# A change to a kernel

A Trainium2 kernel in raw Bass for eight cores. Each change is traced through the code before it is run; then its result is given, and at the end why.

## The inputs

From the reference program:

~~~python
D_MODEL = 1024
BATCH = 8
SEQ = 2048
DEPTH = 1
DEC_BATCH = 128
DEC_SEQ = 1
PAST_LEN = 16384
ATTN_HEADS = 8
ATTN_KV_HEADS = 2
ATTN_HEAD_DIM = 64
WINDOW = 128
ATTN_BLOCK = 128
REL_BUCKETS = 32
REL_MAX_DIST = 128
RET_HEADS = 4
RET_DK = 128
RET_DV = 128
RET_CHUNK = 128
ROPE_BASE = 10000.0
D_FF = 2816
LN_EPS = 1e-5
GN_EPS = 1e-6
ALPHA = (2.0 * DEPTH) ** 0.25
BETA = (8.0 * DEPTH) ** -0.25
ATTN_Q = ATTN_HEADS * ATTN_HEAD_DIM
ATTN_KV = ATTN_KV_HEADS * ATTN_HEAD_DIM
RET_QK = RET_HEADS * RET_DK
RET_V = RET_HEADS * RET_DV
IN_COLS = ATTN_Q + 2 * ATTN_KV + 2 * RET_QK + 2 * RET_V + 2 * D_MODEL
def setup_inputs(seed: int = 0) -> dict:
    key = jax.random.key(seed)
    ks = jax.random.split(key, 24)
    f32 = jnp.float32
    def nrm(k, shape, scale):
        return jax.random.normal(k, shape, f32) * scale
    return {
        "x_prompt": nrm(ks[0], (BATCH, SEQ, D_MODEL), 1.0),
        "x_sample": nrm(ks[1], (DEC_BATCH, DEC_SEQ, D_MODEL), 1.0),
        "cache_k_win": nrm(ks[2], (DEPTH, DEC_BATCH, WINDOW, ATTN_KV_HEADS, ATTN_HEAD_DIM), 1.0),
        "cache_v_win": nrm(ks[3], (DEPTH, DEC_BATCH, WINDOW, ATTN_KV_HEADS, ATTN_HEAD_DIM), 1.0),
        "state_ret": nrm(ks[4], (DEPTH, DEC_BATCH, RET_HEADS, RET_DK, RET_DV), 0.3),
        "rel_bias": nrm(ks[5], (REL_BUCKETS, ATTN_HEADS), 0.5),
        "w_in": nrm(ks[6], (DEPTH, D_MODEL, IN_COLS), D_MODEL ** -0.5),
        "attn_sinks": nrm(ks[7], (DEPTH, ATTN_HEADS), 0.5),
        "w_attn_out": nrm(ks[8], (DEPTH, ATTN_Q, D_MODEL), BETA * ATTN_Q ** -0.5),
        "w_ret_out": nrm(ks[9], (DEPTH, RET_V, D_MODEL), BETA * RET_V ** -0.5),
        "w_o": nrm(ks[10], (DEPTH, D_MODEL, D_MODEL), BETA * D_MODEL ** -0.5),
        "ffn1_w_up": nrm(ks[11], (DEPTH, D_MODEL, 2 * D_FF), D_MODEL ** -0.5),
        "ffn1_w_down": nrm(ks[12], (DEPTH, D_FF, D_MODEL), BETA * D_FF ** -0.5),
        "ffn2_w_up": nrm(ks[13], (DEPTH, D_MODEL, 2 * D_FF), D_MODEL ** -0.5),
        "ffn2_w_down": nrm(ks[14], (DEPTH, D_FF, D_MODEL), BETA * D_FF ** -0.5),
        "ln1_g": 1.0 + nrm(ks[15], (DEPTH, D_MODEL), 0.01),
        "ln1_b": nrm(ks[16], (DEPTH, D_MODEL), 0.01),
        "ln2_g": 1.0 + nrm(ks[17], (DEPTH, D_MODEL), 0.01),
        "ln2_b": nrm(ks[18], (DEPTH, D_MODEL), 0.01),
        "ln3_g": 1.0 + nrm(ks[19], (DEPTH, D_MODEL), 0.01),
        "ln3_b": nrm(ks[20], (DEPTH, D_MODEL), 0.01),
    }
~~~

## The kernel

This version passes the check below. Parts that the changes do not touch are left out, as marked.

~~~python
import numpy as np
from contextlib import ExitStack
import concourse.bass as bass
import concourse.mybir as mybir
from concourse.bass_utils import run_bass_kernel_spmd
F32 = mybir.dt.float32
BF16 = mybir.dt.bfloat16
AF = mybir.ActivationFunctionType
ALU = mybir.AluOpType
AX = mybir.AxisListType
NCORES = 8
D = 1024
SEQ = 2048
DFF = 2816
NJ = DFF // 128
NP2 = NJ // 2
NW = 6
NS = 16
SMP = 8
NCOL = 16 + 8 * 128
PAST = 16384
ALPHA = 2.0 ** 0.25
LNC = 0.5 / ALPHA
LNE = 1e-5 / (ALPHA * ALPHA)
# ... lines 25 to 28 left out
GAMMAS = [1.0 - 2.0 ** (-5.0 - h) for h in range(4)]
# ... lines 30 to 77 left out
        self.bank = {}
# ... lines 79 to 89 left out
def place(t):
    return (NS, 0) if t == SMP else (128, 16 + 128 * t)
def tiles_of(blk, st):
    return [SMP] * ((blk, st) in ((0, "f1"), (1, "m"), (1, "f2"))) + [0, 1, 2, 3, 4, 5, 6, 7]
def groups_of(blk, st):
    return [(0, 272, [SMP, 0, 1]) if SMP in tiles_of(blk, st) else (16, 256, [0, 1]), (272, 384, [2, 3, 4]), (656, 384, [5, 6, 7])]
def group_with(t):
    return 0 if t in (SMP, 0, 1) else (1 if t < 5 else 2)
FF = ("f1", "f2")
def up_units(blk, which):
    if (blk, which) == (0, 0):
        first = [(0, 0), (1, 0), (0, 1), (1, 1), (2, 0), (2, 1), (0, 2), (1, 2), (2, 2)]
# ... lines 102 to 108 stand in the diff
def slot_of(which, j):
    return (j + 3 * which) % NW
def ln_list():
    out = []
    for blk in range(2):
        out += [(blk, st, t) for st in ("f1", "m", "f2") for t in tiles_of(blk, st)]
    return out
LNS = ln_list()
LN_AT = {k: i for i, k in enumerate(LNS)}
def lo_of(blk, t):
    return 128 if blk == 0 and t == 0 else 0
# ... lines 120 to 127 stand in the diff
    def din(name, shape):
        return nc.dram_tensor(name, list(shape), F32, kind="ExternalInput").ap()
# ... lines 130 to 163 left out
    with ExitStack() as es:
# ... lines 165 to 169 left out
        def mark(name, *key):
            return sem(name), C.tick(name, *key)
        def landed(name, *key):
            return sem(name), C.tick(name, *key, by=16)
        def done(name, *key):
            return sem(name), C.upto(name, *key)
        ps = es.enter_context(nc.psum_tensor("ps", [128, 8, 512], F32))
# ... lines 177 to 190 left out
        A = Region(SB_BASE, SB_END)
        hTg = [A.alloc([128, 8, n], BF16, "hT") for col, n, tl in groups_of(0, "f1")]
        lg_t = A.alloc([128, D], F32, "lg")
        lb_t = A.alloc([128, D], F32, "lb")
        hx = [A.alloc([128, D], F32, "hx") for _ in range(3)]
# ... lines 196 to 209 left out
        stL = [A.alloc([128, 2, 6], F32, "stL") for _ in range(2)]
        mvL = [A.alloc([128, 8], F32, "mvL") for _ in range(2)]
# ... lines 212 to 218 left out
        qkT32 = A.alloc([128, 8, NS], F32, "qkT32")
        oTs = A.alloc([128, 4, NS], F32, "oTs")
        orTs = A.alloc([128, 8, NS], BF16, "orTs")
        gxS = A.alloc([128, 4, 128], F32, "gxS")
# ... lines 223 to 237 left out
        R = Region(a0, b0)
# ... lines 239 to 243 left out
        qs = [R.alloc([128, 4, 128], F32, "qs") for _ in range(2)]
        tB = R.alloc([128, 4, 128], F32, "tB")
        qaT = R.alloc([128, 2, 4, 384], BF16, "qaT")
        R = Region(b0, u0)
# ... lines 248 to 251 left out
        gx = [R.alloc([128, 4, 128], F32, "gx") for _ in range(2)]
# ... lines 253 to 259 left out
        R = Region(b0 + 34816, u0)
        qsS = [R.alloc([128, 4, 128], F32, "qsS") for _ in range(2)]
# ... lines 262 to 266 left out
        vr32 = at(s0, [128, 512], F32, "vr32")
# ... lines 268 to 271 left out
        R = Region(c0_, s0)
        Sp = [R.alloc([128, 4, 128], F32, "Sp") for _ in range(6)]
        vbc = [R.alloc([128, 4, 128], F32, "vbc") for _ in range(6)]
# ... lines 275 to 282 left out
        def heads(buf, P=128):
            return buf[0:P].rearrange("p h d -> p (h d)")
        def bank2(b, P):
            return ps[0:P, b:b + 2, :].rearrange("p a b -> p (a b)")
        def quads(b, P=128, n=128):
# ... lines 288 to 292 left out
        def hT(kc, col, n):
            g = 0 if col < 272 else (1 if col < 656 else 2)
            o = col - (0, 272, 656)[g]
            return hTg[g][:, kc, o:o + n]
# ... lines 297 to 300 left out
        def _(e):
            held = {}
            turn = {}
            ALL = (0, 1, 2, 3, 4, 5, 6, 7)
# ... lines 305 to 308 left out
            def take(key, freed, banks=ALL):
                i = turn.get(banks, 0)
                turn[banks] = i + 1
                b = banks[i % len(banks)]
                if b in held:
                    e.wait_ge(*done(*held[b]))
                held[b] = freed
                C.bank[key] = b
                return b
# ... lines 318 to 322 left out
            def tr_hT(n):
                t = LNS[n][2]
                P, col = place(t)
# ... lines 326 to 330 left out
            def up_unit(blk, which, u):
                j, g = up_units(blk, which)[u]
                col, n, tl = groups_of(blk, FF[which])[g]
# ... lines 334 to 340 left out
            def down(blk, which, t):
                P, col = place(t)
                n = LN_AT[(blk, FF[which], t)]
                us = [u for u, (j, g) in enumerate(up_units(blk, which)) if g == group_with(t)]
                e.wait_ge(*done("act", blk, which, us[-1]))
                if t == SMP:
                    b = take(("ln", n), ("ln_res", n))
                    for j in range(NJ):
                        for c in range(4):
                            ins = e.matmul(ps[32 * c:32 * c + NS, b, 0:256], lhsT=actT[:, j, 0:NS], rhs=wdn[:, j, c * 256:(c + 1) * 256],
                                           start=(j == 0), stop=(j == NJ - 1))
                    ins.then_inc(*mark("ln_in", n))
                    return
                b = take_pair(("ln", n), ("ln_res", n))
                for dh in range(2):
# ... lines 356 to 361 stand in the diff
                e.wait_ge(*done("d_wqa" if c < 4 else "d_wkv", blk))
                if c == 0:
                    e.wait_ge(*done("hT", LN_AT[(blk, "f1", tl[-1])]))
                b = take(("qk", blk, g, c), ("qk_ev", blk, g, c), SEVEN)
                for kc in range(8):
                    wq = wqa[:, kc, c * 128:(c + 1) * 128] if c < 4 else wkv[:, kc, 0:128]
                    ins = e.matmul(ps[:, b, 0:n], lhsT=wq, rhs=hT(kc, col, n), start=(kc == 0), stop=(kc == 7))
                ins.then_inc(*mark("qk", blk, g, c))
            def project(blk, t, name, w, lo, n, freed):
                P, col = place(t)
                e.wait_ge(*done("d_" + w, blk))
# ... lines 373 to 378 stand in the diff
            def p_qr(blk, t):
                project(blk, t, "qr", "wqr", 0, 512, ("qs", blk, t, 0))
            def p_kr(blk, t):
                project(blk, t, "kr", "wkr", 0, 512, ("qs", blk, t, 1))
            def p_vr(blk, t):
                project(blk, t, "vr", "wvr", 0, 512, ("vr32",) if t == SMP else ("vsc", blk, t))
# ... lines 385 to 440 left out
            def ret_out(blk, t):
                first = blk == 0 and t == 0
# ... lines 443 to 498 left out
            def smp_slot(s):
# ... lines 500 to 505 left out
                if s == 4:
# ... lines 507 to 527 stand in the diff
                        ins = e.transpose(out=b[:, h * 128:h * 128 + NS], in_=rgS[0:NS, h, :], identity=idb[0:NS, 0:NS])
                    ins.then_inc(*mark("ortr", 0, SMP))
# ... lines 530 to 542 left out
            def chunk(blk, g, f):
                col, n, tl = groups_of(blk, "m")[g]
# ... lines 545 to 556 left out
            def out_proj(blk, t):
                P, col = place(t)
# ... lines 559 to 584 left out
            for blk in range(2):
                tl = tiles_of(blk, "f1")
                f1 = [LN_AT[(blk, "f1", t)] for t in tl]
                units = up_units(blk, 0)
                for u, (j, g) in enumerate(units):
# ... lines 590 to 595 stand in the diff
                        b = take(("su", q), ("su_cp", q))
                        e.matmul(ps[:, b, :], lhsT=cst[:, C_J:C_J + 128], rhs=G[:, 2 * q:2 * q + 2, :].rearrange("p a b -> p (a b)"),
                                 start=True, stop=True).then_inc(*mark("su_mm", q))
                e.wait_ge(*done("d_wdn", blk, 0, NP2 - 1))
                for i, t in enumerate(tl):
                    down(blk, 0, t)
# ... lines 602 to 658 left out
                l4, l5, l6, l7 = [LN_AT[(blk, "m", t)] for t in (4, 5, 6, 7)]
# ... lines 660 to 665 left out
                tr_hT(l4)
                units = up_units(blk, 1)
# ... lines 668 to 686 stand in the diff
                P = place(LNS[n][2])[0]
                e.wait_ge(*done("ln_h", n))
                if n >= 2 and ("tr", n - 2) in C.at:
                    e.wait_ge(*done("tr", n - 2))
                e.copy(out=hb[n % 2][0:P], in_=hx[n % 3][0:P]).then_inc(*mark("hb", n))
            def ev_hT(n):
                P, col = place(LNS[n][2])
                e.wait_ge(*done("tr", n))
                e.copy(out=hT(slice(0, 8), col, P),
                       in_=half(C.bank.get(("tr", n), 0)).rearrange("p (a b) -> p a b", b=128)[:, :, 0:P]).then_inc(*mark("hT", n))
            def silu(blk, which, u):
# ... lines 698 to 701 left out
                e.activation(out=sg[u % 2][:, 0:n], in_=ps[:, C.bank.get(("up", blk, which, u, 0), 0), 0:n],
                             func=AF.Silu).then_inc(*mark("silu", blk, which, u))
            def ev_qs(blk, t, i):
                P = place(t)[0]
                name = "qr" if i == 0 else "kr"
# ... lines 707 to 714 stand in the diff
                    e.wait_ge(*done("ri", blk, t - 2))
                e.copy(out=qkT[t % 2][:].rearrange("p a b -> p (a b)"), in_=half(C.bank.get(("qkT", blk, t), 0))).then_inc(*mark("qkT", blk, t))
# ... lines 717 to 734 left out
            def ev_va(blk, t):
# ... lines 736 to 738 left out
                if t == SMP:
                    e.copy(out=kvout[0:P, :], in_=ps[0:P, b, 0:256]).then_inc(*mark("kvout", 0))
                    e.copy(out=kvb[0:P, :], in_=ps[0:P, b, 0:256]).then_inc(*mark("kvb"))
                elif blk == 1 and t == 7:
                    e.copy(out=va[:, t + 1, :], in_=ps[:, b, 128:256]).then_inc(*mark("va", blk, t))
                    e.copy(out=kvout[:], in_=ps[:, b, 0:256]).then_inc(*mark("kvout", 1))
# ... lines 745 to 756 stand in the diff
                e.wait_ge(*done("gn_sh", blk, t))
                if t != SMP and t > 0:
                    e.wait_ge(*done("rg", blk, t - 1))
                for h in range(4):
                    ins = e.activation(out=(onS if t == SMP else on)[0:P, h, :], in_=ps[0:P, b, h * 128:(h + 1) * 128], func=AF.Identity,
                                       scale=mvG[0:P, h, 3:4], bias=mvG[0:P, h, 4:5])
                ins.then_inc(*mark("gn", blk, t))
            def ev_orT(blk, t):
                P, col = place(t)
                e.wait_ge(*done("ortr", blk, t))
                b = half(C.bank.get(("orT", blk, t), 0))
                if t == SMP:
                    e.copy(out=orTs[:, 4:8, :], in_=b.rearrange("p (a b) -> p a b", b=128)[:, 0:4, 0:NS]).then_inc(*mark("orT", blk, t))
                    return
                e.copy(out=orT[:, :, col:col + P], in_=b.rearrange("p (a b) -> p a b", b=128)).then_inc(*mark("orT", blk, t))
# ... lines 772 to 774 left out
            def smp_slot(s):
                if s == 1:
                    e.wait_ge(*done("s_qktr"))
                    e.copy(out=qkT32[:].rearrange("p a b -> p (a b)"), in_=ps[:, C.bank.get(("s_qkT",), 0), 0:128]).then_inc(*mark("s_qkT"))
                    e.wait_ge(*done("d_KT", 0))
                    e.wait_ge(*done("qk_ev", 0, 0, 4))
                    e.copy(out=KT[:, :, 0], in_=kaT[:, 0:NS]).then_inc(*mark("s_kT"))
                if s == 3:
                    e.wait_ge(*done("s_negm"))
                    e.activation(out=p_s[:], in_=ps[:, C.bank.get(("s_eT",), 0), 0:128], func=AF.Exp, bias=smS[:, 1:2],
                                 accum_out=smS[:, 2:3]).then_inc(*mark("s_exp"))
                    e.activation(out=smS[:, 3:4], in_=sinkp[:], func=AF.Exp, bias=smS[:, 1:2]).then_inc(*mark("s_sink"))
                if s == 4:
                    e.wait_ge(*done("s_ptr"))
                    e.copy(out=pT_s[:].rearrange("p b h -> p (b h)"), in_=half(C.bank.get(("s_pT",), 0))[:, 0:128]).then_inc(*mark("s_pT"))
# ... lines 790 to 804 stand in the diff
                    ev_PT(blk, 7, 1)
                if f == 1:
                    ev_Sb(blk, 7)
                    tanh_gr(blk, 7)
                    ev_orT(blk, 6)
                    group_out(blk, 7)
# ... lines 811 to 814 left out
            def tanh_gate(blk, g, f, k):
# ... lines 816 to 820 left out
                e.activation(out=th[f % 2][k][:, 0:n], in_=ps[:, C.bank.get(("pb", blk, g, f, 2 * k), 0), 0:n], func=AF.Tanh,
                             scale=0.5).then_inc(*mark("th%d" % k, blk, g, f))
            e.wait_ge(*done("d_cst"))
            e.copy(out=idb[:], in_=ident).then_inc(*mark("idb"))
            e.wait_ge(*done("su_mm", "tt"))
            e.copy(out=TTs[:], in_=ps[0:8, C.bank.get(("su", "tt"), 0), 0:128]).then_inc(*mark("su_cp", "tt"))
            e.wait_ge(*done("su_mm", "bias"))
            e.copy(out=bias_s[:], in_=ps[:, C.bank.get(("su", "bias"), 0), 0:8]).then_inc(*mark("su_cp", "bias"))
            for blk in range(2):
                tl = tiles_of(blk, "f1")
# ... lines 831 to 836 stand in the diff
                        e.copy(out=BT[:, 2 * q:2 * q + 2, :].rearrange("p a b -> p (a b)"), in_=ps[:, C.bank.get(("su", q), 0), :]).then_inc(*mark("su_cp", q))
                for i, t in enumerate(tl):
                    if i >= 2:
                        ev_hT(f1[i - 2])
                    cast_hb(f1[i])
                ev_qs(blk, 0, 0)
                ev_qs(blk, 0, 1)
                ev_hT(f1[-2])
# ... lines 845 to 851 stand in the diff
                    ev_qs(0, SMP, 1)
                ev_qs(blk, 1, 0)
# ... lines 854 to 898 left out
                l4, l5, l6, l7 = [LN_AT[(blk, "m", t)] for t in (4, 5, 6, 7)]
                cast_hb(l4)
                late.append(l4)
                for n in late[:-1]:
                    ev_hT(n)
                late = [l4]
# ... lines 905 to 929 stand in the diff
                h = hx[n % 3][0:P]
                e.wait_ge(*done("d_hx%d" % (n % 3), n))
                e.wait_ge(*done("ln_in", n))
                if t == SMP:
                    for c in range(4):
                        q = hx[n % 3][0:P, c * 256:(c + 1) * 256]
                        ins = e.scalar_tensor_tensor(out=q, in0=ps[32 * c:32 * c + P, C.bank.get(("ln", n), 0), 0:256], scalar=LNC, in1=q,
                                                     op0=ALU.mult, op1=ALU.add)
                    ins.then_inc(*mark("ln_res", n))
                else:
                    e.scalar_tensor_tensor(out=h, in0=bank2(C.bank.get(("ln", n), 0), P), scalar=LNC, in1=h, op0=ALU.mult,
                                           op1=ALU.add).then_inc(*mark("ln_res", n))
            def normalize(n):
                blk, st, t = LNS[n]
                P = place(t)[0]
                h, sl, mv = hx[n % 3][0:P], stL[n % 2], mvL[n % 2]
                e.wait_ge(*done("ln_res", n))
                for a in range(2):
                    e.bn_stats(out=sl[0:P, a, :], in_=hx[n % 3][0:P, a * 512:(a + 1) * 512]).then_inc(*mark("dve"))
                own()
                e.bn_aggr(out=mv[0:P, 0:2], in_=sl[0:P].rearrange("p a b -> p (a b)")).then_inc(*mark("dve"))
                own()
                e.wait_ge(*done("d_ln", blk, st))
                e.tensor_scalar(out=mv[0:P, 2:3], in0=mv[0:P, 1:2], scalar1=LNE, scalar2=None, op0=ALU.add).then_inc(*mark("ln_var", n))
                e.scalar_tensor_tensor(out=h, in0=h, scalar=mv[0:P, 0:1], in1=lg_t[0:P], op0=ALU.subtract, op1=ALU.mult).then_inc(*mark("dve"))
                own()
                e.wait_ge(*done("ln_pow", n))
                e.scalar_tensor_tensor(out=h, in0=h, scalar=mv[0:P, 3:4], in1=lb_t[0:P], op0=ALU.mult, op1=ALU.add).then_inc(*mark("ln_h", n))
            def gate_up(blk, which, u):
                j, g = up_units(blk, which)[u]
                col, n, tl = groups_of(blk, FF[which])[g]
# ... lines 961 to 964 left out
            def ev_qk(blk, g, c):
                col, n, tl = groups_of(blk, "f1")[g]
# ... lines 967 to 1013 left out
            def group_stats(blk, t):
                P = place(t)[0]
                e.wait_ge(*done("ri", blk, t))
                if t == SMP:
                    e.wait_ge(*done("gn", blk, 7))
                if t != SMP and t > 0:
                    e.wait_ge(*done("gn", blk, t - 1))
                b = C.bank.get(("ri", blk, t), 0)
                for h in range(4):
                    e.bn_stats(out=stG[0:P, h, :], in_=ps[0:P, b, h * 128:(h + 1) * 128]).then_inc(*mark("dve"))
                own()
                for h in range(4):
                    e.bn_aggr(out=mvG[0:P, h, 0:2], in_=stG[0:P, h, :]).then_inc(*mark("dve"))
                own()
                if t == SMP:
                    e.tensor_scalar(out=mvG[0:P, :, 2:3], in0=mvG[0:P, :, 1:2], scalar1=4.0, scalar2=4.0 * GN_EPS, op0=ALU.mult,
                                    op1=ALU.add).then_inc(*mark("gn_var", blk, t))
                else:
                    e.scalar_tensor_tensor(out=mvG[0:P, :, 2:3], in0=mvG[0:P, :, 1:2], scalar=4.0, in1=cst[0:P, C_EPS:C_EPS + 4].unsqueeze(2),
                                           op0=ALU.mult, op1=ALU.add).then_inc(*mark("gn_var", blk, t))
            def group_shift(blk, t):
                P = place(t)[0]
                e.wait_ge(*done("gn_pow", blk, t))
                e.scalar_tensor_tensor(out=mvG[0:P, :, 4:5], in0=mvG[0:P, :, 0:1], scalar=-1.0, in1=mvG[0:P, :, 3:4], op0=ALU.mult,
                                       op1=ALU.mult).then_inc(*mark("gn_sh", blk, t))
            def scale_v(blk, t):
                e.wait_ge(*done("pj_vr", blk, t))
                if t >= 2:
                    e.wait_ge(*done("ru", blk, t - 2))
# ... lines 1043 to 1053 stand in the diff
                    e.wait_ge(*done("Sb", blk, t - 1))
                e.tensor_tensor(out=heads(Sst), in0=ps[:, C.bank.get(("ru", blk, t), 0), :], in1=heads(Sst), op=ALU.add).then_inc(*mark("dve"))
                own()
                e.tensor_tensor(out=Sst[:], in0=Sst[:], in1=cst[:, C_GC:C_GC + 4].unsqueeze(2).to_broadcast([128, 4, 128]),
                                op=ALU.mult).then_inc(*mark("Sst", blk, t))
            def smp_slot(s):
                if s == 2:
                    for g in range(2):
                        e.wait_ge(*done("s_sc%d" % g))
                        e.tensor_tensor(out=e_s[:, :, g * 4:(g + 1) * 4], in0=ps[:, C.bank.get(("s_sc", g), 0), 0:64].rearrange("p (b h) -> p b h", h=4),
                                        in1=bias_s[:, g * 4:(g + 1) * 4].unsqueeze(1).to_broadcast([128, NS, 4]), op=ALU.add).then_inc(*mark("s_e", g))
                if s == 3:
                    e.wait_ge(*done("s_etr"))
                    e.wait_ge(*done("d_sinkp"))
                    e.tensor_reduce(out=smS[:, 0:1], in_=ps[:, C.bank.get(("s_eT",), 0), 0:128], axis=AX.X, op=ALU.max).then_inc(*mark("dve"))
                    own()
                    e.tensor_scalar(out=smS[:, 1:2], in0=smS[:, 0:1], scalar1=sinkp[:], scalar2=-1.0, op0=ALU.max, op1=ALU.mult).then_inc(*mark("s_negm"))
                    e.wait_ge(*done("s_sink"))
                    e.tensor_tensor(out=smS[:, 4:5], in0=smS[:, 2:3], in1=smS[:, 3:4], op=ALU.add).then_inc(*mark("dve"))
                    own()
# ... lines 1074 to 1090 stand in the diff
                    group_stats(blk, 7)
                if f == 1:
                    group_shift(blk, 7)
# ... lines 1094 to 1097 left out
            def merge(blk, g, f, k):
# ... lines 1099 to 1102 left out
                e.scalar_tensor_tensor(out=t_, in0=t_, scalar=1.0, in1=ps[:, C.bank.get(("pb", blk, g, f, 2 * k + 1), 0), 0:n],
                                       op0=ALU.add, op1=ALU.mult).then_inc(*mark("m%d" % k, blk, g, f))
            e.memset(Sst[:], 0.0)
            e.memset(Lsb[:], MASKV).then_inc(*mark("dve"))
            own()
            e.wait_ge(*done("su_cp", "tt"))
            e.tensor_copy(out=Lsb[:, 128:256], in_=TTs[:]).then_inc(*mark("lsb"))
            for blk in range(2):
# ... lines 1111 to 1116 stand in the diff
                    e.wait_ge(*done("d_sinks"))
                    e.tensor_scalar(out=nsinkb[:], in0=sinkb[:], scalar1=-1.0, scalar2=None, op0=ALU.mult).then_inc(*mark("dve"))
                e.tensor_copy(out=Ssc[:, :, 256:257], in_=sinkb[:].unsqueeze(2)).then_inc(*mark("dve"))
                own()
# ... lines 1121 to 1149 left out
                for g in range(3):
                    back = groups_of(blk, "m")[g - 1][2] if g > 0 else []
                    for f in range(8):
                        merge(blk, g, f, 0)
                        merge(blk, g, f, 1)
                        if g == 0:
                            tail(f, blk)
# ... lines 1157 to 1172 stand in the diff
            def load_up(blk, which, j):
                if j >= NW:
                    e.wait_ge(*done("up", blk, which, last_unit(blk, which, j - NW), 1))
                k = slot_of(which, j)
                e.dma_start(out=wup[k][:].rearrange("p a b c -> p (a b c)"), in_=wup_d[which][j]).then_inc(*landed("d_wup%d" % k, blk, which, j))
            def load_dn(blk, which, q):
                e.dma_start(out=wdn[:, 2 * q:2 * q + 2, :].rearrange("p a b -> p (a b)"), in_=wdn_d[which][q]).then_inc(*landed("d_wdn", blk, which, q))
            def load_x(blk, g):
                col, n, tl = groups_of(blk, "f1")[g]
                if n < hTg[g].shape[2]:
                    e.dma_start(out=hT(slice(0, 8), col, n), in_=xt[blk][g].rearrange("p (a b) -> p a b", a=8)).then_inc(*landed("d_x%d" % g, blk))
# ... lines 1184 to 1212 left out
            def gate_out(blk, t):
                P = place(t)[0]
                e.wait_ge(*done("gn", blk, t))
                e.wait_ge(*done("gx", blk, t))
                if t == SMP:
                    e.tensor_tensor(out=rgS[0:P], in0=onS[0:P], in1=gxS[0:P], op=ALU.mult).then_inc(*mark("rg", blk, t))
                    return
                if t > 0:
                    e.wait_ge(*done("ortr", blk, t - 1))
                e.tensor_tensor(out=rg[:], in0=on[:], in1=gx[t % 2][:], op=ALU.mult).then_inc(*mark("rg", blk, t))
            def smp_kv(x):
                e.wait_ge(*done("d_vbc%d" % (x % 6), x))
                e.wait_ge(*done("d_Sp%d" % (x % 6), x))
                e.tensor_tensor(out=vbc[x % 6][:], in0=vbc[x % 6][:], in1=qkT32[:, 4:8, x].unsqueeze(2).to_broadcast([128, 4, 128]),
                                op=ALU.mult).then_inc(*mark("s_kv", x))
# ... lines 1228 to 1233 left out
            def inv_ln(n):
                P, mv = place(LNS[n][2])[0], mvL[n % 2]
                e.wait_ge(*done("ln_var", n))
                e.tensor_tensor(out=mv[0:P, 3:4], in0=mv[0:P, 2:3], in1=mhalf[0:P], op=ALU.pow).then_inc(*mark("ln_pow", n))
            def inv_gn(blk, t):
                P = place(t)[0]
                e.wait_ge(*done("gn_var", blk, t))
                e.tensor_tensor(out=mvG[0:P, :, 3:4], in0=mvG[0:P, :, 2:3], in1=mhalf[0:P].unsqueeze(1).to_broadcast([P, 4, 1]),
                                op=ALU.pow).then_inc(*mark("gn_pow", blk, t))
# ... lines 1243 to 1248 left out
            for j in range(3, NW):
                load_up(0, 0, j)
            for blk in range(2):
                tl = tiles_of(blk, "f1")
# ... lines 1253 to 1263 stand in the diff
                load_in("wqr", wqr, wr_d["wqr"], blk)
                load_in("wkr", wkr, wr_d["wkr"], blk)
# ... lines 1266 to 1325 left out
                for j in range(NW, NJ + NW):
                    if j < NJ:
# ... lines 1328 to 1338 stand in the diff
                    load_up(1, 0, 1)
                    load_x(1, 1)
                    load_up(1, 0, 2)
# ... lines 1342 to 1348 stand in the diff
            def source(n):
                blk, st, t = LNS[n]
                if st == "f1":
                    return xs if t == SMP else rows(xp, blk, t)
                return rows(h1_d if st == "m" else h2_d, blk, t)
            def target(n):
                blk, st, t = LNS[n]
                if st == "f2":
                    return ys if t == SMP else rows(yp, blk, t)
                return rows(h1_d if st == "f1" else h2_d, blk, t)
            def load_h(n):
                blk, st, t = LNS[n]
                P = place(t)[0]
                if st != "f1":
                    m = LN_AT[(0 if t == SMP and st == "m" else blk, "f1" if st == "m" else "m", t)]
                    e.wait_ge(*done("d_st%d" % (m % 3), m))
# ... lines 1365 to 1370 stand in the diff
                    e.wait_ge(*done("d_st%d" % (n % 3), n))
                    if LNS[n][1] != "f2":
                        e.wait_ge(*done("hb", n))
                    load_h(n + 3)
            def load_ln(i, blk, st):
                e.dma_start(out=lg_t[:], in_=lng[i].partition_broadcast(128)).then_inc(*landed("d_ln", blk, st))
                e.dma_start(out=lb_t[:], in_=lnb[i].partition_broadcast(128)).then_inc(*landed("d_ln", blk, st))
            def load_rot(ri):
                blk, t = ROTS[ri]
                t = 16 if t == SMP else blk * 8 + t
                e.dma_start(out=rot[ri % 2][:], in_=consts_d[:, NC1 + t * 192:NC1 + (t + 1) * 192]).then_inc(*landed("d_rot%d" % (ri % 2), ri))
# ... lines 1382 to 1385 left out
            def smp_store(x):
                e.wait_ge(*done("s_Sn", x))
                e.dma_start(out=ss_out[x], in_=Sp[x % 6][:].rearrange("p h d -> p (h d)")).then_inc(*landed("d_ss%d" % (x % 6), x))
                if x + 6 < NS:
                    smp_load_v(x + 6)
                if x > 0 and x + 5 < NS:
                    e.wait_ge(*done("d_ss%d" % ((x - 1) % 6), x - 1))
                    e.wait_ge(*done("s_so", x - 1))
                    smp_load(x + 5)
# ... lines 1395 to 1409 left out
            for blk in range(2):
# ... lines 1411 to 1442 left out
                if blk == 1:
                    e.wait_ge(*done("kvout", 1))
                    e.dma_start(out=kwp, in_=kvout[:, 0:128]).then_inc(*landed("d_kvo", 1))
                    e.dma_start(out=vwp, in_=kvout[:, 128:256]).then_inc(*landed("d_kvo", 1))
                    e.wait_ge(*done("Sst", 1, 7))
                    e.dma_start(out=sp_out, in_=Sst[:].rearrange("p h d -> p (h d)")).then_inc(*landed("d_out"))
                for t in tiles_of(blk, "m"):
                    put_h(LN_AT[(blk, "m", t)])
                load_ln(2, blk, "f2")
                if blk == 0:
                    e.wait_ge(*done("d_vscr"))
                    e.wait_ge(*done("pb", 0, 2, 7, 3))
                    e.wait_ge(*done("pj_gr", 0, SMP))
# ... lines 1456 to 1464 stand in the diff
            for i in range(3):
                e.wait_ge(sem("d_st%d" % i), C.total["d_st%d" % i])
            for i in range(6):
                e.wait_ge(sem("d_ss%d" % i), C.total["d_ss%d" % i])
# ... lines 1469 to 1497 left out
    for blk in range(2):
        for g, (col, n, tl) in enumerate(groups_of(blk, "f1")):
            m["xt%d%d" % (blk, g)] = by_rows(cols[:, 1024 * blk + col:1024 * blk + col + n])
    return m
def kernel(x_prompt, x_sample, cache_k_win, cache_v_win, state_ret, rel_bias, w_in, attn_sinks,
# ... lines 1503 to 1516 left out
    for c in range(NCORES):
        m = dict(shared)
        sl = slice(c * NS, (c + 1) * NS)
# ... lines 1520 to 1529 left out
    R = list(res.results)
# ... lines 1531 to 1539 left out
~~~

## The check

Each version is built for the chip and then run in the instruction-level simulator with its race detector on. The run must end, and the outputs must be finite and agree with the reference within bounds. A version can fail by a data race, a semaphore race, a deadlock, NaN or inf, wrong values, a read of memory that it has not written, or a refusal by the build. The simulator fills memory that was never written with NaN and refuses most reads of bytes that still belong to an earlier tile.

## Change 1, to the kernel above

~~~diff
--- before.py
+++ after.py
@@ -102,7 +102,7 @@
     elif which == 0:
         first = [(j, g) for g in range(3) for j in range(3)]
     else:
-        first = [(j, g) for g in range(2) for j in range(3)] + [(3, 0), (3, 1), (0, 2), (1, 2), (2, 2), (3, 2)]
+        first = [(j, g) for g in range(2) for j in range(3)] + [(3, 0), (3, 1), (4, 0), (4, 1)] + [(j, 2) for j in range(5)]
     return first + [(j, g) for j in range(1 + max(j for j, g in first), NJ) for g in range(3)]
 def last_unit(blk, which, j):
     return max(i for i, u in enumerate(up_units(blk, which)) if u[0] == j)
@@ -120,8 +120,9 @@
 ROTS = [(0, 0), (0, 1), (0, SMP)] + [(0, t) for t in range(2, 8)] + [(1, t) for t in range(8)]
 ROT_AT = {k: i for i, k in enumerate(ROTS)}
 QK_AT = {0: ((1, 0), (1, 1), (1, 2)), 1: ((1, 3), (1, 4)), 2: ((2, 0), (2, 1)), 3: ((2, 2), (2, 3)), 4: ((2, 4),)}
-SMP_AT = {9 + 3 * x: x for x in range(NS)}
-SMP_END = 60
+NSU = 8
+SMP_AT = {9 + 7 * x: x for x in range(NSU)}
+SMP_END = 6
 def emit(C):
     C.start()
     nc = bass.Bass("TRN2", target_bir_lowering=False)
@@ -356,6 +357,8 @@
                     for j in range(NJ):
                         ins = e.matmul(ps[0:P, b + dh, :], lhsT=actT[:, j, col:col + P], rhs=wdn[:, j, dh * 512:(dh + 1) * 512],
                                        start=(j == 0), stop=(j == NJ - 1))
+                    if dh == 0 and n == len(LNS) - 1:
+                        ins.then_inc(*mark("ln_in0", n))
                 ins.then_inc(*mark("ln_in", n))
             def qk(blk, g, c):
                 col, n, tl = groups_of(blk, "f1")[g]
@@ -373,6 +376,13 @@
                 e.wait_ge(*done("hT", LN_AT[(blk, "f1", t)]))
                 wt = {"wqr": wqr, "wkr": wkr, "wvr": wvr, "wgr": wgr, "wkv": wkv}[w]
                 b = take((name, blk, t), freed, tail_banks[0])
+                if t == SMP and n == 512:
+                    for kc in range(8):
+                        for h in range(4):
+                            ins = e.matmul(ps[32 * h:32 * h + NS, b, 0:128], lhsT=hT(kc, col, P), rhs=wt[:, kc, h * 128:(h + 1) * 128],
+                                           start=(kc == 0), stop=(kc == 7))
+                    ins.then_inc(*mark("pj_" + name, blk, t))
+                    return
                 for kc in range(8):
                     ins = e.matmul(ps[0:P, b, 0:n], lhsT=hT(kc, col, P), rhs=wt[:, kc, lo:lo + n], start=(kc == 0), stop=(kc == 7))
                 ins.then_inc(*mark("pj_" + name, blk, t))
@@ -507,21 +517,20 @@
                     smp_tr_p()
                 if s == 5:
                     smp_pv()
-            def smp_unit(u):
-                if u - 1 in SMP_AT:
-                    x = SMP_AT[u - 1]
-                    e.wait_ge(*done("s_Sn", x))
-                    b = take(("s_so", x), ("s_oT", x))
-                    for h in range(4):
-                        ins = e.matmul(ps[:, b, h:h + 1], lhsT=Sp[x % 6][:, h, :], rhs=qkT32[:, h, x:x + 1], start=True, stop=True)
-                    ins.then_inc(*mark("s_so", x))
+            def smp_state(x):
+                e.wait_ge(*done("s_Sn", x))
+                b = take(("s_so", x), ("s_oT", x))
+                for h in range(4):
+                    ins = e.matmul(ps[:, b, h:h + 1], lhsT=Sp[x % 6][:, h, :], rhs=qkT32[:, h, x:x + 1], start=True, stop=True)
+                ins.then_inc(*mark("s_so", x))
+            def smp_end(u):
                 if u == SMP_END:
                     e.wait_ge(*done("s_oT", NS - 1))
                     b = take(("ri", 0, SMP), ("gn", 0, SMP))
                     for h in range(4):
                         ins = e.transpose(out=ps[0:NS, b, h * 128:(h + 1) * 128], in_=oTs[:, h, :], identity=ident)
                     ins.then_inc(*mark("ri", 0, SMP))
-                if u == SMP_END + 4:
+                if u == SMP_END + 10:
                     e.wait_ge(*done("rg", 0, SMP))
                     b = half(take(("orT", 0, SMP), ("orT", 0, SMP)))
                     for h in range(4):
@@ -590,6 +599,8 @@
                     if j == 0:
                         e.wait_ge(*done("d_x%d" % g, blk))
                     up_unit(blk, 0, u)
+                    if blk == 1:
+                        smp_end(u)
                 if blk == 0:
                     e.wait_ge(*done("d_G"))
                     for q in range(4):
@@ -668,19 +679,21 @@
                 for u, (j, g) in enumerate(units):
                     if u == 2:
                         tr_hT(l5)
-                    if u == 5:
+                    if u == 6:
                         tr_hT(l6)
-                    if u == 8:
+                    if u == 10:
                         tr_hT(l7)
                     if j == 0:
                         for t in groups_of(blk, "f2")[g][2]:
                             e.wait_ge(*done("hT", LN_AT[(blk, "m", t)]))
                     up_unit(blk, 1, u)
+                    if blk == 0 and u - 1 in SMP_AT:
+                        smp_state(SMP_AT[u - 1])
+                e.wait_ge(*done("d_wdn", blk, 1, NP2 - 1))
+                for i, t in enumerate(tiles_of(blk, "f2")):
+                    down(blk, 1, t)
                     if blk == 0:
-                        smp_unit(u)
-                e.wait_ge(*done("d_wdn", blk, 1, NP2 - 1))
-                for t in tiles_of(blk, "f2"):
-                    down(blk, 1, t)
+                        smp_state(NSU + i)
         @block.scalar
         def _(e):
             def cast_hb(n):
@@ -707,8 +720,14 @@
                 e.wait_ge(*done("pj_" + name, blk, t))
                 if t != SMP and t > 0:
                     e.wait_ge(*done("rot", blk, t - 1, i))
-                e.activation(out=heads((qsS if t == SMP else qs)[i], P), in_=ps[0:P, C.bank.get((name, blk, t), 0), :], func=AF.Identity,
-                             scale=(128.0 ** -0.5 if t == SMP and i == 1 else 1.0)).then_inc(*mark("qs", blk, t, i))
+                b = C.bank.get((name, blk, t), 0)
+                if t == SMP:
+                    for h in range(4):
+                        ins = e.activation(out=qsS[i][0:NS, h, :], in_=ps[32 * h:32 * h + NS, b, 0:128], func=AF.Identity,
+                                           scale=(128.0 ** -0.5 if i == 1 else 1.0))
+                    ins.then_inc(*mark("qs", blk, t, i))
+                    return
+                e.activation(out=heads(qs[i]), in_=ps[:, b, :], func=AF.Identity, scale=1.0).then_inc(*mark("qs", blk, t, i))
             def ev_qkT(blk, t):
                 e.wait_ge(*done("qktr", blk, t))
                 if t >= 2:
@@ -745,12 +764,16 @@
                 else:
                     e.copy(out=va[:, t + 1, :], in_=ps[:, b, 0:128]).then_inc(*mark("va", blk, t))
             def tanh_gr(blk, t):
-                P = place(t)[0]
+                b = C.bank.get(("gr", blk, t), 0)
                 e.wait_ge(*done("pj_gr", blk, t))
-                if t != SMP and t >= 2:
+                if t == SMP:
+                    for h in range(4):
+                        ins = e.activation(out=gxS[0:NS, h, :], in_=ps[32 * h:32 * h + NS, b, 0:128], func=AF.Tanh, scale=0.5)
+                    ins.then_inc(*mark("tgr", blk, t))
+                    return
+                if t >= 2:
                     e.wait_ge(*done("rg", blk, t - 2))
-                e.activation(out=heads(gxS if t == SMP else gx[t % 2], P), in_=ps[0:P, C.bank.get(("gr", blk, t), 0), :], func=AF.Tanh,
-                             scale=0.5).then_inc(*mark("tgr", blk, t))
+                e.activation(out=heads(gx[t % 2]), in_=ps[:, b, :], func=AF.Tanh, scale=0.5).then_inc(*mark("tgr", blk, t))
             def group_out(blk, t):
                 P = place(t)[0]
                 b = C.bank.get(("ri", blk, t), 0)
@@ -790,15 +813,9 @@
                 if s == 5:
                     e.wait_ge(*done("s_pv"))
                     e.copy(out=orTs[:, 0:4, :], in_=ps[:, C.bank.get(("s_pv",), 0), 0:64].rearrange("p (b h) -> p h b", h=4)).then_inc(*mark("s_oaT"))
-            def smp_unit(u):
-                if u - 1 in SMP_AT:
-                    x = SMP_AT[u - 1]
-                    e.wait_ge(*done("s_so", x))
-                    e.copy(out=oTs[:, :, x], in_=ps[:, C.bank.get(("s_so", x), 0), 0:4]).then_inc(*mark("s_oT", x))
-                if u == SMP_END + 1:
-                    group_out(0, SMP)
-                if u == SMP_END + 4:
-                    ev_orT(0, SMP)
+            def ev_state(x):
+                e.wait_ge(*done("s_so", x))
+                e.copy(out=oTs[:, :, x], in_=ps[:, C.bank.get(("s_so", x), 0), 0:4]).then_inc(*mark("s_oT", x))
             def tail(f, blk):
                 if f == 0:
                     ev_PT(blk, 7, 0)
@@ -831,6 +848,10 @@
                 f1 = [LN_AT[(blk, "f1", t)] for t in tl]
                 for u, (j, g) in enumerate(up_units(blk, 0)):
                     silu(blk, 0, u)
+                    if blk == 1 and u == SMP_END + 5:
+                        group_out(0, SMP)
+                    if blk == 1 and u == SMP_END + 10:
+                        ev_orT(0, SMP)
                 if blk == 0:
                     for q in range(4):
                         e.wait_ge(*done("su_mm", q))
@@ -845,7 +866,9 @@
                 if blk == 0:
                     ev_va(0, SMP)
                     e.wait_ge(*done("pj_vr", 0, SMP))
-                    e.copy(out=vr32[0:NS, :], in_=ps[0:NS, C.bank.get(("vr", 0, SMP), 0), :]).then_inc(*mark("vr32"))
+                    for h in range(4):
+                        ins = e.copy(out=vr32[0:NS, h * 128:(h + 1) * 128], in_=ps[32 * h:32 * h + NS, C.bank.get(("vr", 0, SMP), 0), 0:128])
+                    ins.then_inc(*mark("vr32"))
                 ev_va(blk, 0)
                 if blk == 0:
                     ev_qs(0, SMP, 0)
@@ -905,25 +928,55 @@
                 cast_hb(l5)
                 ev_hT(l4)
                 for u, (j, g) in enumerate(up_units(blk, 1)):
-                    if u == 2:
-                        cast_hb(l6)
                     if u == 3:
                         ev_hT(l5)
-                    if u == 5:
+                    if u == 4:
+                        cast_hb(l6)
+                    if u == 6:
                         ev_hT(l6)
+                    if u == 7:
                         cast_hb(l7)
-                    if u == 8:
+                    if u == 10:
                         ev_hT(l7)
                     silu(blk, 1, u)
-                    if blk == 0:
-                        smp_unit(u)
+                    if blk == 0 and u - 1 in SMP_AT:
+                        ev_state(SMP_AT[u - 1])
+                if blk == 0:
+                    for x in range(NSU, NS):
+                        ev_state(x)
         @block.vector
         def _(e):
             def own():
                 e.wait_ge(sem("dve"), max(C.total.get("dve", 0), 1))
             def layer_norm(n):
+                if n == len(LNS) - 1:
+                    last_norm(n)
+                    return
                 add_residual(n)
                 normalize(n)
+            def last_norm(n):
+                blk, st, t = LNS[n]
+                b, sl, mv = C.bank.get(("ln", n), 0), stL[n % 2], mvL[n % 2]
+                h = [hx[n % 3][:, a * 512:(a + 1) * 512] for a in range(2)]
+                e.wait_ge(*done("d_hx%d" % (n % 3), n))
+                for a in range(2):
+                    e.wait_ge(*done("ln_in0" if a == 0 else "ln_in", n))
+                    e.scalar_tensor_tensor(out=h[a], in0=ps[:, b + a, :], scalar=LNC, in1=h[a], op0=ALU.mult, op1=ALU.add).then_inc(*mark("dve"))
+                    own()
+                    e.bn_stats(out=sl[:, a, :], in_=h[a]).then_inc(*mark("dve"))
+                own()
+                e.bn_aggr(out=mv[:, 0:2], in_=sl[:].rearrange("p a b -> p (a b)")).then_inc(*mark("dve"))
+                own()
+                e.wait_ge(*done("d_ln", blk, st))
+                e.tensor_scalar(out=mv[:, 2:3], in0=mv[:, 1:2], scalar1=LNE, scalar2=None, op0=ALU.add).then_inc(*mark("ln_var", n))
+                for a in range(2):
+                    e.scalar_tensor_tensor(out=h[a], in0=h[a], scalar=mv[:, 0:1], in1=lg_t[:, a * 512:(a + 1) * 512], op0=ALU.subtract,
+                                           op1=ALU.mult).then_inc(*mark("dve"))
+                own()
+                e.wait_ge(*done("ln_pow", n))
+                for a in range(2):
+                    e.scalar_tensor_tensor(out=h[a], in0=h[a], scalar=mv[:, 3:4], in1=lb_t[:, a * 512:(a + 1) * 512], op0=ALU.mult,
+                                           op1=ALU.add).then_inc(*mark("ln_h%d" % a, n))
             def add_residual(n):
                 blk, st, t = LNS[n]
                 P = place(t)[0]
@@ -1043,11 +1096,16 @@
                 e.tensor_tensor(out=vsc[t % 2][:], in0=quads(C.bank.get(("vr", blk, t), 0)),
                                 in1=cst[:, C_DK:C_DK + 4].unsqueeze(2).to_broadcast([128, 4, 128]), op=ALU.mult).then_inc(*mark("vsc", blk, t))
             def gate_r(blk, t):
-                P = place(t)[0]
+                b = C.bank.get(("gr", blk, t), 0)
                 e.wait_ge(*done("tgr", blk, t))
-                buf = gxS if t == SMP else gx[t % 2]
-                e.scalar_tensor_tensor(out=heads(buf, P), in0=heads(buf, P), scalar=1.0,
-                                       in1=ps[0:P, C.bank.get(("gr", blk, t), 0), :], op0=ALU.add, op1=ALU.mult).then_inc(*mark("gx", blk, t))
+                if t == SMP:
+                    for h in range(4):
+                        ins = e.scalar_tensor_tensor(out=gxS[0:NS, h, :], in0=gxS[0:NS, h, :], scalar=1.0,
+                                                     in1=ps[32 * h:32 * h + NS, b, 0:128], op0=ALU.add, op1=ALU.mult)
+                    ins.then_inc(*mark("gx", blk, t))
+                    return
+                e.scalar_tensor_tensor(out=heads(gx[t % 2]), in0=heads(gx[t % 2]), scalar=1.0,
+                                       in1=ps[:, b, :], op0=ALU.add, op1=ALU.mult).then_inc(*mark("gx", blk, t))
             def state(blk, t):
                 e.wait_ge(*done("ru", blk, t))
                 if t > 0:
@@ -1074,17 +1132,12 @@
                     e.reciprocal(out=smS[:, 5:6], in_=smS[:, 4:5]).then_inc(*mark("dve"))
                     own()
                     e.tensor_scalar(out=p_s[:], in0=p_s[:], scalar1=smS[:, 5:6], scalar2=None, op0=ALU.mult).then_inc(*mark("s_np"))
-            def smp_unit(u):
-                if u in SMP_AT:
-                    x = SMP_AT[u]
-                    e.wait_ge(*done("s_kv", x))
-                    for h in range(4):
-                        ins = e.scalar_tensor_tensor(out=Sp[x % 6][:, h, :], in0=Sp[x % 6][:, h, :], scalar=float(GAMMAS[h]),
-                                                     in1=vbc[x % 6][:, h, :], op0=ALU.mult, op1=ALU.add)
-                    ins.then_inc(*mark("s_Sn", x))
-                if u == SMP_END:
-                    group_stats(0, SMP)
-                    group_shift(0, SMP)
+            def smp_new(x):
+                e.wait_ge(*done("s_kv", x))
+                for h in range(4):
+                    ins = e.scalar_tensor_tensor(out=Sp[x % 6][:, h, :], in0=Sp[x % 6][:, h, :], scalar=float(GAMMAS[h]),
+                                                 in1=vbc[x % 6][:, h, :], op0=ALU.mult, op1=ALU.add)
+                ins.then_inc(*mark("s_Sn", x))
             def tail(f, blk):
                 if f == 0:
                     state(blk, 7)
@@ -1111,6 +1164,10 @@
                 tl = tiles_of(blk, "f1")
                 for u in range(len(up_units(blk, 0))):
                     gate_up(blk, 0, u)
+                    if blk == 1 and u == SMP_END + 1:
+                        group_stats(0, SMP)
+                    if blk == 1 and u == SMP_END + 4:
+                        group_shift(0, SMP)
                 for t in tl:
                     layer_norm(LN_AT[(blk, "f1", t)])
                 if blk == 0:
@@ -1157,16 +1214,19 @@
                         if f in (1, 4, 7) and f // 3 < len(back):
                             layer_norm(LN_AT[(blk, "m", back[f // 3])])
                 layer_norm(LN_AT[(blk, "m", 5)])
-                layer_norm(LN_AT[(blk, "m", 6)])
+                add_residual(LN_AT[(blk, "m", 6)])
+                add_residual(LN_AT[(blk, "m", 7)])
                 for u in range(len(up_units(blk, 1))):
-                    if u == 0:
-                        add_residual(LN_AT[(blk, "m", 7)])
-                    if u == 3:
+                    if u == 2:
+                        normalize(LN_AT[(blk, "m", 6)])
+                    if u == 5:
                         normalize(LN_AT[(blk, "m", 7)])
                     gate_up(blk, 1, u)
+                    if blk == 0 and u in SMP_AT:
+                        smp_new(SMP_AT[u])
+                for i, t in enumerate(tiles_of(blk, "f2")):
                     if blk == 0:
-                        smp_unit(u)
-                for t in tiles_of(blk, "f2"):
+                        smp_new(NSU + i)
                     layer_norm(LN_AT[(blk, "f2", t)])
         @block.gpsimd
         def _(e):
@@ -1253,11 +1313,18 @@
                 for j in range(NW, NJ):
                     if blk == 1 and j == NW:
                         e.wait_ge(*done("ln_in", LN_AT[(0, "f2", 7)]))
+                    if blk == 1 and j == NW + 2:
+                        inv_gn(0, SMP)
+                    if blk == 1 and j == NW + 4:
+                        gate_out(0, SMP)
                     load_up(blk, 0, j)
                     if j - NW < NP2:
                         load_dn(blk, 0, j - NW)
                 if blk == 0:
                     e.wait_ge(*done("su_mm", 3))
+                else:
+                    for x in range(NS - 6, NS):
+                        e.wait_ge(*done("d_ss%d" % (x % 6), x))
                 load_in("wqa", wqa, wqa_d, blk)
                 load_in("wkv", wkv, wkv_d, blk)
                 e.wait_ge(*done("up", blk, 0, len(up_units(blk, 0)) - 1, 1))
@@ -1328,11 +1395,9 @@
                         load_up(blk, 1, j)
                     if j - NW < NP2:
                         load_dn(blk, 1, j - NW)
-                    if blk == 0 and 1 <= j - NW <= NS:
-                        smp_kv(j - NW - 1)
+                    if blk == 0 and (j - NW) % 7 in (1, 3, 5) and (j - NW) // 7 * 3 + (j - NW) % 7 // 2 < NSU:
+                        smp_kv((j - NW) // 7 * 3 + (j - NW) % 7 // 2)
                 if blk == 0:
-                    inv_gn(0, SMP)
-                    gate_out(0, SMP)
                     e.wait_ge(*done("up", 0, 1, len(up_units(0, 1)) - 1, 1))
                     load_x(1, 0)
                     load_up(1, 0, 0)
@@ -1342,7 +1407,9 @@
                     load_x(1, 2)
                     for j in range(3, NW):
                         load_up(1, 0, j)
-                for t in tiles_of(blk, "f2"):
+                for i, t in enumerate(tiles_of(blk, "f2")):
+                    if blk == 0:
+                        smp_kv(NSU + i)
                     inv_ln(LN_AT[(blk, "f2", t)])
         @block.sync
         def _(e):
@@ -1365,6 +1432,11 @@
                 e.dma_start(out=hx[n % 3][0:P], in_=source(n)).then_inc(*landed("d_hx%d" % (n % 3), n))
             def put_h(n):
                 P = place(LNS[n][2])[0]
+                if n == len(LNS) - 1:
+                    for a in range(2):
+                        e.wait_ge(*done("ln_h%d" % a, n))
+                        e.dma_start(out=target(n)[:, a * 512:(a + 1) * 512], in_=hx[n % 3][:, a * 512:(a + 1) * 512]).then_inc(*landed("d_st%d" % (n % 3), n))
+                    return
                 e.wait_ge(*done("ln_h", n))
                 e.dma_start(out=target(n), in_=hx[n % 3][0:P]).then_inc(*landed("d_st%d" % (n % 3), n))
                 if n + 3 < len(LNS):
@@ -1456,9 +1528,11 @@
                     for x in range(6):
                         smp_load(x)
                         smp_load_v(x)
-                    for x in range(NS):
+                    for x in range(NSU):
                         smp_store(x)
-                for t in tiles_of(blk, "f2"):
+                for i, t in enumerate(tiles_of(blk, "f2")):
+                    if blk == 0:
+                        smp_store(NSU + i)
                     put_h(LN_AT[(blk, "f2", t)])
             e.wait_ge(sem("d_out"), C.total["d_out"])
             e.wait_ge(sem("d_kvo"), C.total["d_kvo"])
~~~

### Trace

1. The hunks, in diff order.
- `up_units`, second FFN: the opening list grows from 12 units to 15, with (4,0) and (4,1) ahead of group 2.
- Constants: `SMP_AT` becomes 9 + 7x for 8 samples; `SMP_END` becomes 6.
- `down`: a new semaphore `ln_in0` for the last tile.
- `project`: the SMP projection of width 512 goes to four 32-partition strips of one bank.
- PE `smp_unit` splits into `smp_state` and `smp_end`; the latter moves into block 1's first FFN.
- PE second FFN: transposes move to u = 6 and 10; `smp_state` runs at u - 1 in `SMP_AT` and after each `down`.
- Scalar: strip readers for `qsS`, `gxS` and `vr32`; `ev_state`; moved casts.
- Vector: `last_norm`, `gate_r` strips, `smp_new`, moved norms.
- GpSimd: `smp_kv` thinned, `inv_gn` and `gate_out` moved, new `d_ss` waits.
- Sync: half stores of the last tile; `smp_store` split.

2. Unit numbering for `which == 1`. Indices 0 to 5 are (0,0), (1,0), (2,0), (0,1), (1,1), (2,1). Then 6 = (3,0), 7 = (3,1), 8 = (4,0), 9 = (4,1), 10 = (0,2), 11 = (1,2), 12 = (2,2), 13 = (3,2), 14 = (4,2). The rest is j = 5 to 21 by three groups: 51 units, 66 in all. No unit is lost or repeated. In the old list (0,2) was 8 and (1,2) was 9. So `last_unit(0, 1, 0)` moves from 8 to 10, and `last_unit(0, 1, 1)` moves from 9 to 11.

3. Who waits on that number? `load_up` has `e.wait_ge(*done("up", blk, which, last_unit(blk, which, j - NW), 1))`, with NW = 6, on the GpSimd queue. For j = 6 it waits for unit 10. For j = 7 it waits for the second half of unit 11, since slot (7 + 3) % 6 = 4 is that of j = 1.

4. GpSimd order in block 0's second FFN. Trip j = 6: `load_up(0, 1, 6)`, `load_dn`; j - NW = 0, no `smp_kv`. Trip j = 7: `load_up(0, 1, 7)`, `load_dn`, then (7 - 6) % 7 = 1, so x = 0 and `smp_kv(0)`. Later trips give k = 3, 5, 8, 10, 12, 15, 17 for x = 1 to 7; k = 19 would give 8 and is excluded. The last eight run in the tail loop, whose tile list has 8 entries, so 16 samples are covered.

5. Does `smp_kv(0)` arrive in time? Vector, after `gate_up(0, 1, 9)`, calls `smp_new(0)` because `SMP_AT[9] == 0`; it opens with `e.wait_ge(*done("s_kv", x))`. The only printed producer of `s_kv` is `smp_kv`, `.then_inc(*mark("s_kv", x))`. PE, after `up_unit(0, 1, 10)`, has u - 1 = 9 in `SMP_AT`, so it calls `smp_state(0)`, whose first line is `e.wait_ge(*done("s_Sn", x))`. `s_Sn` for 0 comes from `smp_new(0)`.

6. The chain is followed round. PE has issued units 0 to 10 and stands at `s_Sn` 0; unit 11 is behind that wait in its own instruction stream. Vector stands at `s_kv` 0. GpSimd passes j = 6, because unit 10 was issued. At j = 7 it stands at `up` for unit 11, ahead of `smp_kv(0)`. Unit 11 is not issued until PE leaves `s_Sn` 0. Four links close: PE on Vector, Vector on GpSimd, GpSimd on PE.

7. Can something open the cycle? TensorE's early pull of LDWEIGHTS does not help: the Trainium skill states that matmuls themselves keep program order, so unit 11's increments cannot overtake a wait. Could the `up` count be met by other increments? The wait names unit 11 part 1, later than everything issued through unit 10, and a count reached earlier would free weights still in use. The left-out lines of `up_unit` hold its increment, but the key (unit, 1) is as `load_up` reads it. With the old list the same trip waited for unit 9, which PE issued before its stop at u = 10; that is why the 9 start worked before.

8. Later samples: x = 1 has k = 3, j = 9, waiting for unit 13, while Vector asks at u = 16. x = 7 has k = 17, j = 23, last unit of j = 17: 15 + 12·3 + 2 = 53, against u = 58. Both have room. Only x = 0 closes the cycle.

9. The moved block-1 work. `smp_end(6)` marks `ri`; `group_stats` follows `gate_up` 7; GpSimd's `inv_gn` stands before `load_up(1, 0, 8)`, after a wait on unit 7, which PE reaches. `group_shift` at u = 10 needs that `gn_pow`. `gate_out` stands after `load_up(1, 0, 9)`, which waits for unit 11; `gn` comes after silu 11; PE asks for `rg` at u = 16. This part orders cleanly.

10. Strips. `ps[32 * h:32 * h + NS, b, 0:128]` has h = 0 to 3, so partitions 0, 32, 64, 96: legal starts and distinct quadrants. The Trainium skill puts the zero region at bank by written quadrant, so four interleaved start flags do not clear each other. Readers in `ev_qs`, `tanh_gr`, `gate_r` and the `vr32` copies use the same strips. `rgS` still reads `gxS[0:NS]`, all four heads written.

11. Last tile. `ln_in0` is marked after dh = 0 into bank b and the residual of half 1 waits for `ln_in`. `own()` separates dependent Vector steps, and `put_h` waits for `ln_h0` and `ln_h1`. The two stores add to the same `d_st` semaphore, which the end waits for in total. Nothing here comes before step 6 in time.

12. Weighed: the strips and the split last tile close on their own lines. The order in step 6 does not depend on timing, since each of the three queues reaches its wait on every schedule, and it lies in block 0's second FFN. The forecast is a deadlock at the first decode sample's state update: PE at `s_Sn` 0, Vector at `s_kv` 0, GpSimd at `up` unit 11.

Verdict before the run: it deadlocks (chance of passing: 3 in 100).

### Result

The version deadlocked.

~~~text
DeadlockException: Deadlock detected!
simulate(): machine quiescent with 5 timeline(s) still parked — deadlock:
  Core 0: PE waits for DVE, DVE waits for PL, PL waits for PE.
  Core 0: PE is stuck at I-4732 (EventSemaphore, just before kernel.py:524): s_Sn (Sem190) is 0 and must be >= 1. DVE I-15170 (TensorScalarPtr, kernel.py:1138) would add 1, but comes 4 instructions after I-15166, where DVE is stuck; 15 more instructions would add to it.
  Core 0: DVE is stuck at I-15166 (EventSemaphore, just before kernel.py:1138): s_kv (Sem216) is 0 and must be >= 1. PL I-17332 (TensorTensor, kernel.py:1286) would add 1, but comes 5 instructions after I-17327, where PL is stuck; 15 more instructions would add to it.
  Core 0: PL is stuck at I-17327 (EventSemaphore, just before kernel.py:1237): up (Sem106) is 154 and must be >= 156. PE I-4747 (Matmult, kernel.py:340) would add 1, but comes 15 instructions after I-4732, where PE is stuck; 373 more instructions would add to it.
  Core 0: ACT is stuck at I-12904 (EventSemaphore, just before kernel.py:818): s_so (Sem191) is 0 and must be >= 1. PE I-4737 (Matmult, kernel.py:524) would add 1, but comes 5 instructions after I-4732, where PE is stuck; 15 more instructions would add to it.
  Core 0: SP is stuck at I-18047 (EventSemaphore, just before kernel.py:1460): s_Sn (Sem190) is 0 and must be >= 1. DVE I-15170 (TensorScalarPtr, kernel.py:1138) would add 1, but comes 4 instructions after I-15166, where DVE is stuck; 15 more instructions would add to it.
~~~

## Trying a fix

Step 6 found it: `up` 154, needed 156, is unit 11's second half, two increments per unit. `smp_kv(0)` must precede `load_up(0, 1, 7)`; residues 0, 2, 4 supply that. Same slip, likely: `ri`'s bank, freed only by `gn` after silu 11, comes round again in unit 10.

~~~diff
--- before.py
+++ after.py
@@ -849,5 +849,5 @@
                 for u, (j, g) in enumerate(up_units(blk, 0)):
                     silu(blk, 0, u)
-                    if blk == 1 and u == SMP_END + 5:
+                    if blk == 1 and u == SMP_END + 3:
                         group_out(0, SMP)
                     if blk == 1 and u == SMP_END + 10:
@@ -1167,5 +1167,5 @@
                     if blk == 1 and u == SMP_END + 1:
                         group_stats(0, SMP)
-                    if blk == 1 and u == SMP_END + 4:
+                    if blk == 1 and u == SMP_END + 2:
                         group_shift(0, SMP)
                 for t in tl:
@@ -1396,5 +1396,5 @@
                     if j - NW < NP2:
                         load_dn(blk, 1, j - NW)
-                    if blk == 0 and (j - NW) % 7 in (1, 3, 5) and (j - NW) // 7 * 3 + (j - NW) % 7 // 2 < NSU:
+                    if blk == 0 and (j - NW) % 7 in (0, 2, 4) and (j - NW) // 7 * 3 + (j - NW) % 7 // 2 < NSU:
                         smp_kv((j - NW) // 7 * 3 + (j - NW) % 7 // 2)
                 if blk == 0:
~~~

`smp_kv(0)` now follows `load_up(0, 1, 6)`, whose unit 10 PE issues before `smp_state(0)`. The eight samples fall at k = 0, 2, 4, 7, 9, 11, 14, 16, each ahead of Vector's demand. In block 1, `group_shift` follows unit 8 and `group_out` silu 9, so at most six banks are taken before `gn`. The remaining risks are left-out aliases of `onS` and a fault in the tail that the deadlock hid. Chance of passing: 80 in 100.

The patched version passed the check.

The run confirms that all three hunks together pass, though not on a chip; the deadlock is cured. The `SMP_END` moves were not tested alone: "comes round again in unit 10" guesses at `up_unit`'s left-out lines. On the same guess, "at most six banks are taken before `gn`" counts only units 7 to 9; PE may take a seventh for unit 10's first half before it asks for the `ri` bank. "must precede `load_up(0, 1, 7)`" is too strong: starting `SMP_AT` at 10 would let PE issue unit 11 before its stop.

## Why change 1 failed

The deciding rule is in the code: each queue runs in order, and each wait needs an instruction that stands behind another stuck queue's wait. Before the change, `last_unit(0, 1, 1)` was 9, so trip j = 7 waited for a unit that PE issued before its stop after unit 10. A chip would hang too; the Trainium skill lists unsatisfiable semaphore waits as a hang cause.

The trace in hindsight. The forecast was right. Step 6 decided it, and the message confirms the links it lists and all three stop points. Its "Four links close" is a miscount: step 6 and the message both name three links, PE on Vector, Vector on GpSimd and GpSimd on PE.

Step 8 is false on x = 7: "last unit of j = 17: 15 + 12·3 + 2 = 53". Trip k = 17 is j = 23, and `if j < NJ:` with NJ = 22 skips `load_up`. The last such wait is at j = 21, for j = 15: 15 + 10·3 + 2 = 47. Against 58 there is still room.

Step 9's "This part orders cleanly" rested on left-out lines of `up_unit`. If it takes two banks per unit from `ALL`, unit 10 would return to the `ri` bank and wait for `gn`, which followed `silu` 11. The patched version moves `group_out` to follow `silu` 9. No run kept the old placement with the first deadlock gone, so whether it would have stopped stays open.

To carry over. When a change reorders or lengthens a unit list, recompute every index derived from it, such as `last_unit`, and compare it with fixed unit numbers at which another queue stops to wait for work queued behind that index.
